# A change to a kernel

A Trainium2 kernel in raw Bass. Each change is traced through the code before it is run; then its result is given, and at the end why.

## The inputs

From the reference program:

~~~python
D_MODEL = 1024
BATCH = 1
SEQ = 1024
DEPTH = 2
GRID_W = 64
CTX_LEN = 256
EPS = 1e-6
ROPE_THETA = 10000.0
Q_BLOCK = 128
MIX_HALF = D_MODEL // 2
A_HEAD_DIM = 64
A_HEADS = MIX_HALF // A_HEAD_DIM
A_KV_HEADS = A_HEADS // 4
A_GROUP = A_HEADS // A_KV_HEADS
B_NOPE_DIM = 64
B_ROPE_DIM = 32
B_V_DIM = 64
B_HEADS = MIX_HALF // B_V_DIM
B_Q_RANK = D_MODEL // 4
B_KV_RANK = D_MODEL // 8
C_WIDTH = MIX_HALF
C_ORDER = 2
C_SHORT_K = 3
C_POS_EMB = 33
C_FILTER_HIDDEN = 64
C_DECAY_TARGET = 1e-2
C_DECAY_FRAC_SHORT = 0.3
C_DECAY_FRAC_LONG = 1.5
D_INNER = MIX_HALF
D_HEAD_DIM = 64
D_HEADS = D_INNER // D_HEAD_DIM
D_GROUPS = 2
D_STATE = 128
D_CONV_K = 3
D_CHUNK = 128
FF_HIDDEN = 4 * D_MODEL
A_SCALE = A_HEAD_DIM ** -0.5
B_SCALE = (B_NOPE_DIM + B_ROPE_DIM) ** -0.5
EVEN_KV_SIZES = (A_KV_HEADS * A_HEAD_DIM, A_KV_HEADS * A_HEAD_DIM, B_KV_RANK, B_ROPE_DIM)
EVEN_Q_SIZES = (A_HEADS * A_HEAD_DIM, B_Q_RANK)
EVEN_KV_COLS = sum(EVEN_KV_SIZES)
ODD_Z = D_INNER
~~~

The reference program's inputs, by name, type and shape:

~~~text
x: float32 [1, 1024, 1024]
c: float32 [1, 1024]
ctx: float32 [1, 256, 1024]
c_ctx: float32 [1024]
ada_w: float32 [2, 1024, 6144]
ada_b: float32 [2, 6144]
norm_g: float32 [2, 4, 1024]
ff_w1: float32 [2, 1024, 4096]
ff_w2: float32 [2, 4096, 1024]
at_w_in: float32 [1, 1024, 1184]
at_w_out: float32 [1, 1024, 1024]
ga_q_norm: float32 [1, 64]
ga_k_norm: float32 [1, 64]
ml_q_norm: float32 [1, 256]
ml_kv_norm: float32 [1, 128]
ml_w_q_up: float32 [1, 256, 768]
ml_w_kv_up: float32 [1, 128, 1024]
lc_w_in: float32 [1, 1024, 3088]
lc_w_out: float32 [1, 1024, 1024]
hy_short_w: float32 [1, 3, 1536]
hy_short_b: float32 [1, 1536]
hy_w1: float32 [1, 33, 64]
hy_b1: float32 [1, 64]
hy_w2: float32 [1, 64, 64]
hy_b2: float32 [1, 64]
hy_w3: float32 [1, 64, 2048]
hy_freq: float32 [1, 64]
hy_skip: float32 [1, 2, 512]
mb_conv_w: float32 [1, 3, 1024]
mb_conv_b: float32 [1, 1024]
mb_a_log: float32 [1, 2, 8]
mb_dt_bias: float32 [1, 2, 8]
mb_d_skip: float32 [1, 8]
mb_norm: float32 [1, 512]
~~~

## The kernel

This version passes the check below. Parts that the changes do not touch are left out, as marked.

~~~python
from contextlib import ExitStack, contextmanager
import math
import numpy as np
import concourse.bass as bass
from concourse import mybir
F32 = mybir.dt.float32
F32R = mybir.dt.float32r
ACT = mybir.ActivationFunctionType
ALU = mybir.AluOpType
AX = mybir.AxisListType
P = 128
D = 1024
KT = D // P
LAT, CTX = 1024, 256
TOK = LAT + CTX
CHUNKS = [(0, 512), (512, 512), (1024, 256)]
# ... lines 17 to 21 left out
BANK = 512
# ... lines 23 to 38 left out
FOLD = LAT // 2
# ... lines 40 to 46 left out
HALF = FOLD // 2
STAGES = []
def tile(nc, mem, name, shape, side="left", dtype=F32):
    return mem.enter_context(nc.sbuf_tensor(name, shape, dtype, side=side, allow_name_mangling=True))
def tile_r(nc, mem, name, shape, side="left"):
    return tile(nc, mem, name, shape, side, F32R)
@contextmanager
def stage(nc, names, also=()):
    STAGES.append(names)
    sems = [nc.alloc_semaphore(f"{n}_{len(STAGES)}") for n in names.split()]
    with ExitStack() as mem:
        yield mem, sems
    nc.clear_and_free_semaphores(sems + list(also))
    nc.all_engine_barrier(sem_only=True)
def vec(g, name, i=0, n=1):
    at = VEC[name][0] + i
    return g.vec[:, at:at + n]
# ... lines 64 to 66 left out
class Modulation:
    SLOTS = 3
    def __init__(self, nc, g, d, mem, sems, pieces, banks):
        self.g, self.w_in, self.order, self.banks = g, sems[:3], pieces, banks
        self.sel_in, self.made, self.copied, self.turned, self.biased, self.folded = sems[3:]
# ... lines 72 to 89 left out
        s, bank = i % self.SLOTS, self.banks[i % len(self.banks)]
# ... lines 91 to 133 left out
def opening(nc, g, d):
    RING, NEEDED = 4, 4
    spans = CHUNKS
    C = len(spans)
# ... lines 138 to 140 left out
    with stage(nc, names) as (mem, sems):
        cond_in, ones_in, vectors_in = sems[:3]
        x_in = sems[3:6]
        cond_ready, gain_ready, squared, used, logged, rstd, scaled, rounded, split, w_first = sems[6:16]
# ... lines 145 to 148 left out
        rs = tile(nc, mem, "rstd_x", [P, TOK])
        mod = lambda part, k, c: g.mod[:, 0, part, k, stream[c]:stream[c] + 1]
        AFTER = {6: 4, 9: 5, 12: 6, 15: 7, 18: 8, 21: 9}
        with nc.Block() as block:
            @block.sync
            def _(sp):
                def load_x(c):
                    a, n = spans[c]
                    sp.dma_start(x[:, :, a:a + n], d["x"][:, :, a:a + n]).then_inc(x_in[c], 16)
                sp.dma_start(g.cond[:], d["cond"]).then_inc(cond_in, 16)
                sp.dma_start(g.ones[:], d["ones"]).then_inc(ones_in, 16)
                load_x(0)
                ada.load(sp, 0)
                ada.load_selector(sp)
                sp.dma_start(g.vec[:], d["vec"]).then_inc(vectors_in, 16)
                sp.dma_start(g.ident[:], d["ident"]).then_inc(vectors_in, 16)
                for i in range(1, NEEDED):
                    ada.load(sp, i)
                load_x(1)
                load_x(2)
                for i in range(NEEDED, A):
                    ada.load(sp, i)
                for t in range(2):
                    sp.dma_start(g.first_raw[:, t], d["w_qk"][t]).then_inc(w_first, 16)
                sp.wait_ge(w_first, 32)
# ... lines 174 to 240 left out
            def _(dve):
# ... lines 242 to 247 left out
                LAG = 2
# ... lines 249 to 271 left out
    def __init__(self, nc, mem, sems, product, after, shape=(KT, P), own=None, made=0, brought=0, turn=0):
        self.raw_in, (self.rounded, self.split) = sems[:2], sems[2:]
        self.product, self.after = product, after
# ... lines 275 to 312 left out
def project_attention(nc, g, d, sc):
    TILES = 5
    units = [(t, a, n) for t in range(TILES) for a, n in CHUNKS]
    U = len(units)
    C = len(CHUNKS)
    names = "raw_in0 raw_in1 w_rounded w_split tabs_in product raw_out squared meaned logged rstd normed rotated halves roped res_rounded res_split stored0 stored1"
    names += " ada_in0 ada_in1 ada_in2 sel_in made copied turned biased folded"
    PIECES = (3, 0)
# ... lines 321 to 472 left out
def project_low(nc, g, d, sc, q_low, kv_low, up):
    C = len(CHUNKS)
    PIECES = (3, 0, 1, 2)
# ... lines 476 to 500 left out
            def _(sp):
                for t in range(2):
                    ring.load(sp, t, d["w_low"][:, PIECES[t]])
                for dst, src in ((up.cos[:], "cos_b"), (up.sin[:], "sin_b")):
                    sp.dma_start(dst, d[src]).then_inc(tabs_in, 16)
                for t in range(2, 4):
                    ring.load(sp, t, d["w_low"][:, PIECES[t]])
                for dst, src in ((up.wv, "w_v_up"), (up.wk, "w_k_up"), (up.wq, "w_q_up")):
                    sp.dma_start(dst[:], d[src]).then_inc(up_in, 16)
                sp.wait_ge(key_split, C)
                sp.dma_start(sc.kr_hi, key_hi[rows, :].bitcast(F32)).then_inc(key_stored, 16)
                sp.dma_start(sc.kr_lo, key_lo[rows, :].bitcast(F32)).then_inc(key_stored, 16)
                for j in range(KTILES):
                    sp.wait_ge(v_out, j + 1)
                    sp.dma_start(sc.v_a[:, j, :], vt[:, j % 2, :]).then_inc(v_stored[j % 2], 16)
                sp.wait_ge(up_in, 48)
                sp.wait_ge(key_stored, 32)
                for s in range(2):
                    sp.wait_ge(v_stored[s], 16 * (KTILES // 2))
# ... lines 520 to 632 left out
def project_up(nc, g, d, sc, q_low, kv_low, up):
# ... lines 634 to 640 left out
    kept = area[:].rearrange("p x s k n -> p (x s k n)")
# ... lines 642 to 648 left out
    C, BANKS, SLOTS, VS, RANKS = len(CHUNKS), 5, 3, 2, 8
    units = [(t, kind, i, a, n) for t, (kind, i) in enumerate(TILES) for a, n in CHUNKS]
# ... lines 651 to 657 left out
    for u, (t, kind, i, a, n) in enumerate(units):
# ... lines 659 to 676 left out
    with stage(nc, names) as (mem, sems):
        pair_in, leading_in, product, v_out, v_stored, rounded, turned, added, split = sems[:9]
# ... lines 679 to 688 left out
        with nc.Block() as block:
            @block.sync
            def _(sp):
# ... lines 692 to 708 left out
                for t in range(HERE):
                    sp.wait_ge(split, tile_split[t])
                    store(t)
                    if t < len(other):
                        dst, part = other[t]
# ... lines 714 to 767 left out
            def _(act):
                for j in range(KTILES):
                    act.wait_ge(product, j + 1)
                    act.activation(vres[:, j // VS, j % VS, :], g.ps[:, j % BANKS, :], ACT.Copy).then_inc(v_out, 1)
                def round_turned(u):
                    t, kind, i, a, n = units[u]
                    act.wait_ge(added, added_of[u])
                    act.activation(hi[t % SLOTS][:, a:a + n], res[:, added_of[u] % 2, 0:n], ACT.Copy).then_inc(rounded, 1)
                for u, (t, kind, i, a, n) in enumerate(units):
                    if t >= SLOTS and a == 0:
                        act.wait_ge(stored[t % SLOTS], stored_by[t - SLOTS])
                    if kind != "rope":
                        act.wait_ge(product, bank_of[u] + 1)
                        act.activation(hi[t % SLOTS][:, a:a + n], g.ps[:, bank_of[u] % BANKS, 0:n], ACT.Copy, scale=B_SCALE if kind == "nope" else 1.0).then_inc(rounded, 1)
                    if u and units[u - 1][1] == "rope":
                        round_turned(u - 1)
                    if u == ROWS_AFTER:
                        act.wait_ge(rowed, 1)
                        act.activation(heads.max_rows[:, 0, :], area[0:8, 0:P], ACT.Copy).then_inc(row_copied, 1)
# ... lines 787 to 816 left out
            def _(pool):
                for u, (t, kind, i, a, n) in enumerate(units):
                    if kind != "rope":
                        continue
                    r = added_of[u]
                    pool.wait_ge(turned, turned_of[u])
                    if r > 2:
                        pool.wait_ge(split, split_no[[w for w in range(U) if added_of[w] == r - 2 and units[w][1] == "rope"][0]])
                    pool.tensor_tensor(res[:, r % 2, 0:n], t1[:, r % 2, 0:n], t2[:, r % 2, 0:n], ALU.add).then_inc(added, 1)
def attention(nc, g, sc, out, w_next):
    PAIRS, RING, LAG, WIDE, CYCLE = 8, 5, 2, 512, 22
    BLOCKS = ((0, 512, 0, KTILES), (512, 512, 0, KTILES), (1024, 256, LAT // P, KTILES))
    B = len(BLOCKS)
    units = [(pair, b) for pair in range(PAIRS) for b in range(B)]
# ... lines 831 to 835 left out
    T_BANKS, S_BANK, V_BANK, ROW_BANK, SUM_BANK = (0, 1, 6), 2, 5, 7, 7
# ... lines 837 to 849 left out
        u, at = pair * B, pair * CYCLE
# ... lines 851 to 875 left out
    with stage(nc, names) as (mem, sems):
        w_in, w_rounded, w_split, late_stored, sems = *sems[:4], sems[4:]
# ... lines 878 to 889 left out
        with nc.Block() as block:
# ... lines 891 to 965 left out
            def _(pe):
                def scores_of(i):
# ... lines 968 to 974 left out
                    for h in range(2):
# ... lines 976 to 978 left out
                        dst = g.ps[:, T_BANKS[(2 * i + h) % 3], 0:nq]
# ... lines 980 to 1059 left out
            def _(act):
# ... lines 1061 to 1066 left out
                def exponents(i):
                    u, kt = slots[i]
                    nq = BLOCKS[units[u][1]][1]
                    if i >= RING:
                        act.wait_ge(valued, i - RING + 1)
                        act.wait_ge(added, added_by[i - RING + 1] if i - RING in first else added_by[i - RING])
                    for h in range(2):
                        act.wait_ge(scored, 2 * i + h + 1)
                        act.activation(pt[:, i % RING, h, 0:nq], g.ps[:, T_BANKS[(2 * i + h) % 3], 0:nq], ACT.Exp).then_inc(exped, 1)
# ... lines 1076 to 1129 left out
            def _(pool):
                for i, (u, kt) in enumerate(slots):
                    lo = BLOCKS[units[u][1]][2]
                    nq = BLOCKS[units[u][1]][1]
                    if kt == lo:
                        continue
                    pool.wait_ge(exped, 2 * i + 2)
                    if kt == lo + 1 and u >= 2:
                        pool.wait_ge(spread, u - 1)
                    total = acc[:, u % 2, :, 0:nq]
                    if kt > lo + 1:
                        pool.wait_ge(added, added_by[i] - 1)
                    old = total if kt > lo + 1 else pt[:, (i - 1) % RING, :, 0:nq]
                    pool.tensor_tensor(total, old, pt[:, i % RING, :, 0:nq], ALU.add).then_inc(added, 1)
def out_and_mlp(nc, g, src, w_out, w_ff, x_from, x_mid, x_to, layer, norm_to, tokens, ring, w_next=None, next_to=None, narrow_next=None, w_after=()):
    EIGHTHS, PIECES, HT, BANKS, TURNS, RING, SLOTS = 8, 8, 4, 6, 3, 3, 3
    SUM_OUT, SUM_X = 6, 7
    spans = chunks_of(tokens)
    C = len(spans)
    stream = [0 if a < LAT else 1 for a, n in spans]
    steps = [(c, None, t) for c in range(C) for t in range(KT)] + [(c, e, j) for c in range(C) for e in range(EIGHTHS) for j in range(PIECES)]
    NEXT, LAST = 12 if norm_to else 0, len(steps)
    steps = steps + [(None, "next", t) for t in range(NEXT)]
    N = len(steps)
    units = [(i, half) for i, (c, e, j) in enumerate(steps) for half in range(1 if e is None or (c is not None and j < HT) else 2)]
    unit_of = {x: u for u, x in enumerate(units)}
    through = [unit_of.get((i, 1), unit_of[i, 0]) + 1 for i in range(N)]
# ... lines 1157 to 1164 left out
    def at_step(c, e, j):
        return KT * C + (c * EIGHTHS + e) * PIECES + j
    JOBS = 2 * C
    chunk = [q % C for q in range(JOBS)]
# ... lines 1169 to 1174 stand in the diff
        where.setdefault(step, []).append(what)
    free = 0
    for q in range(JOBS):
        host = None if q < C or q == JOBS - 1 else chunk[q] + 1
        wide = 2 if host is not None and spans[host][1] < BANK else 1
        if q < C:
            spread = KT * q + KT + (q > 0)
            gate = spread if q == 0 else max(free, at_step(0, 0, 2))
            spread = gate if q == 0 else gate - 2
        else:
# ... lines 1185 to 1188 left out
            gate = spread + 2
        def beat(k):
            return k // 2 if q == 0 or beside_next[q] else wide * k
        put(spread_out_at, spread, q)
        put(root_out_at, spread + (q > 0), q)
# ... lines 1194 to 1200 stand in the diff
        if norms[q]:
            begin = last + 3
            put(spread_x_at, begin - 1, q)
            put(root_x_at, begin - (q == 0), q)
            for k in range(KT):
                at = begin + (k // 4 if q == 0 or beside_next[q] else wide * k)
                put(scale_at, at, (q, k))
                put(shift_at, at, (q, k))
                put(split_at, begin + (k + 2) // 4 if q == 0 or beside_next[q] else at + 2, (q, k))
            free = at + 3
# ... lines 1211 to 1223 stand in the diff
            w_lo.append(tile_r(nc, mem, "w_low", [P, KT, P])[:])
        raw = ring.raw if ring.raw is not None else [tile(nc, mem, "w_raw", [P, KT, P])[:] for _ in range(2)]
        MADE, BROUGHT = ring.made, ring.brought
        hid_hi, hid_lo = tile_r(nc, mem, "hid_high", [P, HT, BANK]), tile_r(nc, mem, "hid_low", [P, HT, BANK])
        hidden = tile(nc, mem, "hid_relu_and_square", [P, 4, BANK])
        relu, square = hidden[:, 0:2, :], hidden[:, 2:4, :]
        sq_out, sq_x = tile(nc, mem, "square_out", [P, 2, BANK]), tile(nc, mem, "square_x", [P, 2, BANK])
        acc_out, acc_x = tile(nc, mem, "squares_then_rstd_of_out", [P, 2, BANK]), tile(nc, mem, "squares_then_rstd_of_x", [P, BANK])
# ... lines 1232 to 1247 left out
        def loads_by(i):
            return 16 * len(range(BROUGHT + (i - BROUGHT) % 2, i + 1, 2))
        def of_chunk(q, k):
            a, n = spans[chunk[q]]
# ... lines 1252 to 1258 stand in the diff
        def source_no(c, k):
            return k + 1 if c == 0 else KT + (C - 1) * k + c
        def mod(which, part, q, k):
            s = stream[chunk[q]]
            return g.mod[:, which[0], part, k, s:s + 1]
        with nc.Block() as block:
            @block.sync
            def _(sp):
# ... lines 1267 to 1271 left out
                    sp.dma_start(raw[i % 2], piece(i)).then_inc(w_in[i % 2], 16)
                def load_x(q, k):
                    v = KT * (q - 1) + k
                    a, n = spans[chunk[q]]
# ... lines 1276 to 1289 stand in the diff
                        sp.dma_start(dst[:, k, a:a + n], out[:, k, a:a + n]).then_inc(x_stored[half], 16)
                for i in range(max(3, BROUGHT + 1)):
                    load_weights(i)
                for i in range(END):
# ... lines 1294 to 1302 left out
                    if 0 <= t < NEXT:
                        sp.wait_ge(convolved, t + 1)
                        sp.dma_start(next_to[:, t, :], next_res[:, t % 2, :]).then_inc(next_stored[t % 2], 16)
# ... lines 1306 to 1312 stand in the diff
            def _(pe):
                def bank_for(u):
                    if u >= BANKS:
# ... lines 1316 to 1321 left out
                        elif what == "next":
                            pe.wait_ge(next_out, count)
                        else:
                            pe.wait_ge(down_free, count)
                    return g.ps[:, u % BANKS, :]
# ... lines 1327 to 1336 stand in the diff
                        if q:
                            pe.wait_ge(scaled, KT * q)
                        pe.matmul(g.ps[:, SUM_X, 0:n], g.ones[:], acc_x[:, 0:n], start=True, stop=True).then_inc(spread_x, 1)
# ... lines 1340 to 1363 left out
                def down_units(i):
# ... lines 1365 to 1367 left out
                    order = [(0, range(HT)), (1, range(HT))]
                    if j == HT:
                        pe.wait_ge(hid_split, (c * EIGHTHS + e) * HT + HT - 1)
                        order = [(0, range(HT - 1)), (1, range(HT - 1)), (0, (HT - 1,)), (1, (HT - 1,))]
# ... lines 1372 to 1507 left out
            def _(dve):
# ... lines 1509 to 1517 left out
                def split_norm(q, k):
# ... lines 1519 to 1521 left out
                    dve.scalar_tensor_tensor(out=low[:, k, b:b + m], in0=turn[:, v % TURNS, 0:m], scalar=mod(norms[q], norms[q][2], q, k),
                                             in1=high[:, k, b:b + m], op0=ALU.add, op1=ALU.subtract).then_inc(split, 1)
                def gate_out(q, k):
                    b, m = spans[chunk[q]]
                    if k == 0:
# ... lines 1527 to 1533 stand in the diff
                        elif k == 0:
                            dve.wait_ge(x_first, 16 * KT)
                        dve.wait_ge(gated, KT * q + k + 1)
                        dve.tensor_tensor(out[:, k, b:b + m], out[:, k, b:b + m], x_tile(q, k), ALU.add).then_inc(x_added, 1)
# ... lines 1538 to 1565 left out
                for i in range(END):
# ... lines 1567 to 1591 left out
                    elif i < N and e is not None:
                        for half in range(2):
# ... lines 1594 to 1597 left out
                            if e == 0:
                                dve.tensor_copy(out[:, m, a:a + n], g.ps[:, u % BANKS, 0:n]).then_inc(down_free, 1)
                            else:
                                dve.tensor_tensor(out[:, m, a:a + n], out[:, m, a:a + n], g.ps[:, u % BANKS, 0:n], ALU.add).then_inc(down_free, 1)
            @block.gpsimd
# ... lines 1603 to 1609 stand in the diff
                    if k > 1:
                        pool.wait_ge(added_out, v)
                    pool.tensor_tensor(acc_out[:, q % 2, 0:n], acc_out[:, q % 2, 0:n], sq_out[:, v % 2, 0:n], ALU.add).then_inc(added_out, 1)
                for i in range(END):
# ... lines 1614 to 1619 stand in the diff
                            pool.wait_ge(x_in[v % RING], 16 * (v // RING + 1))
                            pool.wait_ge(gated, KT * q + k + 1)
                            pool.tensor_tensor(out[:, k, b:b + m], out[:, k, b:b + m], x_tile(q, k), ALU.add).then_inc(x_added, 1)
                    for q, k in square_x_at.get(i, ()):
# ... lines 1624 to 1632 left out
def project_mamba(nc, g, d, high, low, xbc, gate, dt, adt, f):
    TILES, Z_TILES, BANKS = 8, 4, 4
    units = [(t, a, n) for t in range(TILES) for a, n in CHUNKS]
    zunits = [(t, a, n) for t in range(Z_TILES) for a, n in CHUNKS[:2]]
    U, C = len(units), len(CHUNKS)
    WIDE = LAT + CTX + 4
# ... lines 1639 to 1663 left out
            def _(sp):
                for t in range(TILES + Z_TILES):
                    ring.load(sp, t, d["w_xbc"][t] if t < TILES else d["w_z"][t - TILES])
                    if t == 2:
                        for copy in range(2):
                            sp.dma_start(w1[0:33, copy, :], d["hy_w1"]).then_inc(loaded, 16)
                            sp.dma_start(w2[first, copy, :], d["hy_w2"]).then_inc(loaded, 16)
                    if t == TILES:
                        sp.wait_ge(conv, TILES - 1)
                        sp.dma_start(zt[0:33], d["positions"]).then_inc(positions_in, 16)
# ... lines 1674 to 1827 left out
def scan_states(nc, g, d, xbc, dt, adt, out, f):
    CH, H, HD, G = P, 8, 64, 2
    LATC, NC = LAT // CH, TOK // CH
    fwd = list(range(LATC, NC)) + list(range(LATC))
    bwd = list(range(NC - 1, LATC - 1, -1)) + list(range(LATC - 1, -1, -1))
    units = [(dr, c) for pair in zip(fwd, bwd) for dr, c in enumerate(pair)]
    U = len(units)
    ys = [u for u, (dr, c) in enumerate(units) if c < LATC]
    Y = {u: i for i, u in enumerate(ys)}
    first_y = {}
    for u in ys:
        first_y.setdefault(units[u][1], u)
# ... lines 1840 to 1871 stand in the diff
        dec = tile(nc, mem, "decay_source", [P, 2, NC, H])
        whole = tile(nc, mem, "decay_chunk", [P, NC, 2, H])
        au = tile(nc, mem, "adt_spread", [P, 2, H, CH])
# ... lines 1875 to 1883 left out
        ACS, OFF, SEG, GRAM, STATE, Y_BANK = 0, 1, 2, 4, 5, 6
        acs_ps, off_ps = (g.ps[:, x, :].rearrange("p (j l) -> p j l", l=CH) for x in (ACS, OFF))
        seg_ps = g.ps[:, SEG:SEG + 2, :].rearrange("p b (h l) -> p (b h) l", l=CH)
        by_head = lambda ap, shape: ap.unsqueeze(2).to_broadcast(shape)
        NY = len(ys)
        SMALL = NC * H
# ... lines 1890 to 1895 stand in the diff
                sp.dma_start(f.decay_sin[:], d["decay_sin"]).then_inc(decays_in, 16)
# ... lines 1897 to 1902 stand in the diff
                        pe.matmul(g.ps[:, STATE, dr * SMALL:(dr + 1) * SMALL].rearrange("p (c h) -> p c h", h=H), strict[:, dr, :], adt[:, :, 8 * dr:8 * dr + 8], start=True, stop=True)
                    pe.matmul(g.ps[:, STATE, 2 * SMALL:4 * SMALL], g.ones[:], adt[:].rearrange("p c h -> p (c h)"), start=True, stop=True).then_inc(small, 1)
                def running_sums(i):
                    dr, c = units[ys[i]]
                    pe.wait_ge(spread, H * (i + 1))
                    if i >= 1:
                        pe.wait_ge(acs_read, i)
                    for b in range(2):
                        mm = pe.matmul(acs_ps[64 * b:64 * b + 64], g.ones[:, 0:64], au[:, i % 2, b:H:2, :], start=True, stop=True)
                    mm.then_inc(sums, 1)
                    if i >= 1:
                        pe.wait_ge(seg_exp, i)
                    for b in range(2):
                        mm = pe.matmul(g.ps[:, SEG + b, :], strict[:, dr, :], au[:, i % 2, 4 * b:4 * b + 4, :].rearrange("p h l -> p (h l)"), start=True, stop=True)
# ... lines 1917 to 1922 stand in the diff
                    for grp in range(G):
                        mm = pe.matmul(g.ps[:, STATE, grp * 256:(grp + 1) * 256], bt[:, c, grp * P:(grp + 1) * P],
                                       xw[:, u % 2, 4 * grp:4 * grp + 4, :].rearrange("p h x -> p (h x)"), start=True, stop=True)
                    mm.then_inc(state_product, 1)
                def gram_of(i):
                    c = units[ys[i]][1]
                    tok = slice(c * CH, (c + 1) * CH)
                    if i >= 1:
                        pe.wait_ge(masked, i)
                    for grp in range(G):
                        at = grp * CH
                        mm = pe.matmul(g.ps[:, GRAM, at:at + CH], xbc[:, 4 + grp, tok], xbc[:, 6 + grp, tok], start=True, stop=True)
                    mm.then_inc(gram, 1)
                def outputs(i):
# ... lines 1937 to 1942 stand in the diff
                        pe.wait_ge(y_summed, i - 1)
                    for h in range(H):
                        dst = g.ps[64 * (h % 2):64 * (h % 2) + 64, Y_BANK + i % 2, (h // 2) * CH:(h // 2 + 1) * CH]
                        pe.matmul(dst, xd[:, i % 2, h, :], seg[:, i % 2, h, :], start=True, stop=True)
                    if i >= 1:
                        pe.wait_ge(off_scaled, i)
                    for j in range(H // 2):
# ... lines 1950 to 1968 stand in the diff
                    dr, c = units[ys[i]]
                    if i >= 2:
                        act.wait_ge(sums, 2 * (i - 1))
                    for h in range(H):
                        act.activation(au[:, i % 2, h, :], tri[:, dr, :], ACT.Copy, scale=adt[:, c, 8 * dr + h:8 * dr + h + 1]).then_inc(spread, 1)
                def exponents(i):
                    act.wait_ge(sums, 2 * i + 1)
                    if i >= 2:
                        act.wait_ge(off_scaled, i - 1)
                    act.activation(ea[:, i % 2], acs_ps, ACT.Exp).then_inc(acs_read, 1)
                    act.wait_ge(sums, 2 * i + 2)
# ... lines 1980 to 2002 stand in the diff
                        pool.wait_ge(taps_in, 32)
                        rows = slice(0, P)
                        for o in range(2):
                            ahead, behind = f.w3[rows, (2 * o) * W_HY:(2 * o + 1) * W_HY], f.w3[rows, (2 * o + 1) * W_HY:(2 * o + 2) * W_HY]
                            pool.tensor_tensor(f.both[rows, o, 0, :], ahead, behind, ALU.add).then_inc(paired_w, 1)
                            pool.tensor_tensor(f.both[rows, o, 1, :], ahead, behind, ALU.subtract).then_inc(paired_w, 1)
            @block.vector
            def _(dve):
                def weigh(u):
# ... lines 2012 to 2017 stand in the diff
                    dr, c = units[ys[i]]
                    grouped = [P, G, H // G, CH]
                    dve.wait_ge(gram, i + 1)
                    g2 = g.ps[:, GRAM, 0:G * CH].rearrange("p (g l) -> p g l", g=G)
                    dve.tensor_tensor(gm[:, i % 2], g2, tri[:, dr, :].unsqueeze(1).to_broadcast([P, G, CH]), ALU.mult).then_inc(masked, 1)
# ... lines 2023 to 2026 left out
                def update_state(u):
                    dr, c = units[u]
# ... lines 2029 to 2043 left out
                def y_read(i):
                    c = units[ys[i]][1]
                    diag = g.ps[:, Y_BANK + i % 2, :].rearrange("p (t l) -> p t l", l=CH)
                    dve.wait_ge(off_scaled, i + 1)
                    dve.tensor_tensor(off[:, i % 2], diag, off[:, i % 2], ALU.add).then_inc(y_summed, 1)
                    dve.wait_ge(y_summed, i + 1)
# ... lines 2050 to 2059 stand in the diff
                dve.memset(st[:], 0.0).then_inc(cleared, 1)
                dve.wait_ge(cleared, 1)
                dve.wait_ge(decayed, 2)
                for dr in range(2):
# ... lines 2064 to 2092 left out
def hyena_spectra(nc, g, d, f, y_to, z_from):
# ... lines 2094 to 2096 left out
    with stage(nc, names) as (mem, sems):
        tables_in, taps, row_taps, weighed, row_weighed, paired, row_paired, row_put, folded, product, read_out, halved, joined = sems[:13]
        stored = sems[13:16]
        gated, squared, square_used, logged, rstd, normed, y_stored, z_in, cleared, z_folded = sems[16:]
# ... lines 2101 to 2106 left out
        y, gate, z, fold = f.y, f.gate, f.z, f.fold
# ... lines 2108 to 2112 left out
        w3, both, dec, dec_sin = f.w3, f.both, f.decay, f.decay_sin
# ... lines 2114 to 2337 left out
    at = (2 + t) * KT * P
    return f.fold_memory[:, at:at + KT * P].rearrange("p (k n) -> p k n", k=KT)
def long_convs(nc, g, d, f, u3_src, y_src, w_next):
# ... lines 2341 to 2343 left out
    with stage(nc, names) as (mem, sems):
# ... lines 2345 to 2357 left out
        WIDE = FOLD + 1
# ... lines 2359 to 2374 left out
        with nc.Block() as block:
            @block.sync
            def _(sp):
                for o in range(ORD):
# ... lines 2379 to 2382 left out
                    for n in range(2 * FT):
# ... lines 2384 to 2390 left out
                        if w in (3, 4):
                            at, kept = factor[w - 3]
# ... lines 2393 to 2512 left out
            def _(pool):
                for v in range(ORD * CT):
                    e, fs, s = eb[:, v % 2, :], fb[:, v % 2, :], sym[:, v % 2, :]
                    pool.wait_ge(sym_out, 2 * (v + 1))
                    if v >= 2:
                        pool.wait_ge(times, 2 * (v - 1))
                    pool.tensor_tensor(s[:, 0:HALF], e[:, 0:HALF], e[:, HALF:FOLD], ALU.add).then_inc(e_made, 1)
                    pool.tensor_tensor(s[:, FOLD:HALF:-1], e[:, 0:HALF], e[:, HALF:FOLD], ALU.subtract).then_inc(e_made, 1)
                    pool.tensor_copy(s[:, HALF:HALF + 1], fs[:, 0:1]).then_inc(e_made, 1)
            @block.vector
            def _(dve):
                for o in range(ORD):
# ... lines 2525 to 2564 left out
                    for ct in range(CT):
# ... lines 2566 to 2593 left out
                        kept = factor[o][1][:, ct, :]
# ... lines 2595 to 2607 left out
        g.ps = mem.enter_context(nc.psum_tensor("psum", [P, 8, BANK], F32))
        g.vec = sb("small_vectors", [P, NVEC])
        g.ident = sb("identity", [P, P])
        g.ones = sb("all_ones", [P, P])
# ... lines 2612 to 2638 left out
    sc.heads.mem = ExitStack()
# ... lines 2640 to 2653 left out
def layer_1(nc, g, d, sc):
# ... lines 2655 to 2657 left out
    with ExitStack() as mixer:
        xbc = tile(nc, mixer, "xbc", [P, 8, TOK], "right")
# ... lines 2660 to 2665 left out
            f.gate = tile(nc, memory, "gate", [P, 4, LAT], "right")[:]
# ... lines 2667 to 2732 left out
def hyena_tables():
# ... lines 2734 to 2743 left out
    order = np.concatenate([np.arange(0, HALF, 2), np.arange(1, HALF, 2), np.arange(FOLD, HALF, -2), np.arange(FOLD - 1, HALF, -2)])
# ... lines 2745 to 2773 left out
def lay_out(i):
# ... lines 2775 to 2811 left out
    def put(name, cols, at=0):
        v[:cols.shape[0], VEC[name][0] + at:VEC[name][0] + at + cols.shape[1]] = cols
    put("ada_b", np.repeat(feature_tiles(i["ada_b"]), 2, axis=1))
    put("norm_g", np.repeat(feature_tiles(i["norm_g"]), 2, axis=1))
    put("gain_k", np.tile(i["ga_k_norm"][0], 2)[:, None])
    put("gain_q", np.tile(i["ga_q_norm"][0], 2)[:, None])
# ... lines 2818 to 2824 left out
    put("d_skip", feature_tiles(np.repeat(i["mb_d_skip"][0], 64)))
    put("mb_norm", feature_tiles(i["mb_norm"][0]))
    put("dt_bias", np.tile(i["mb_dt_bias"][0].reshape(1, 16), (P, 1)))
    put("a_log", np.tile(i["mb_a_log"][0].reshape(1, 16), (P, 1)))
    put("hy_b1", np.tile(i["hy_b1"][0], 2)[:, None])
    put("hy_b2", np.tile(i["hy_b2"][0], 2)[:, None])
    put("freq", np.tile(i["hy_freq"][0], 2)[:, None])
# ... lines 2832 to 2847 left out
~~~

## The check

Each version is built for the chip and then run in the instruction-level simulator with its race detector on. The run must end, and the outputs must be finite and agree with the reference within bounds. A version can fail by a data race, a semaphore race, a deadlock, NaN or inf, wrong values, a read of memory that it has not written, or a refusal by the build. The simulator fills memory that was never written with NaN and refuses most reads of bytes that still belong to an earlier tile. The race detector takes semaphore waits and drains, with what follows from them, as order. Queue order serves between TensorE's matmuls and transposes, except in the row-tile case below; on another engine it does not order a compute instruction's write after an earlier compute instruction's read, whatever the distance. It also counts as data races, when nothing orders them, two engines on one PSUM bank and 32-partition quadrant, reads included; two matmuls from different row tiles of one tiling mode into one bank and quadrant; and two Pool instructions in which different Q7 cores both read or both write the same 16 partitions, the cores being counted from each operand's start partition. A wait on an engine's compute instruction covers its earlier compute instructions. Most reads of SBUF or PSUM bytes last written under another tensor's name are refused, padding included.

## Change 1, to the kernel above

~~~diff
--- before.py
+++ after.py
@@ -1169,6 +1169,7 @@
     gates = [(layer, GATE_A) if q < C else (layer, GATE_M) for q in range(JOBS)]
     norms = [(layer, SCALE_M, SHIFT_M) if q < C else norm_to for q in range(JOBS)]
     quick = [q in (0, JOBS - 1) for q in range(JOBS)]
+    closing = [not NEXT and q == JOBS - 1 for q in range(JOBS)]
     beside_next = [NEXT > 0 and q == JOBS - 1 for q in range(JOBS)]
     load_at, square_at, spread_out_at, root_out_at, gate_at, store_at, square_x_at, spread_x_at, root_x_at, scale_at, shift_at, split_at = ({} for _ in range(12))
     def put(where, step, what):
@@ -1194,7 +1195,7 @@
         for k in range(KT):
             put(gate_at, gate + beat(k), (q, k))
             put(square_x_at, gate + beat(k) + 1, (q, k))
-            put(load_at, 0 if q == 0 else gate - 3 if k < RING else gate + beat(k - RING) + (0 if beside_next[q] else 2), (q, k))
+            put(load_at, 0 if q == 0 else gate - 3 if k < RING or closing[q] else gate + beat(k - RING) + (0 if beside_next[q] else 2), (q, k))
         last = gate + beat(KT - 1)
         put(store_at, last + 2, q)
         free = last + 1
@@ -1211,13 +1212,13 @@
     END = max(max(list(split_at) + list(store_at)) + 1, N + 1)
     names = ("w_in0 w_in1 w_rounded w_split src_rounded src_split product copied squared_out added_out spread_out logged_out rstd_out "
              "x_in0 x_in1 x_in2 x_first gated x_added x_stored0 x_stored1 squared_x added_x spread_x logged_x rstd_x scaled shifted split "
-             "up_free hid_squared hid_rounded hid_split down_free next_out stepped convolved next_stored0 next_stored1")
+             "up_free hid_squared hid_rounded hid_split down_free next_out stepped convolved next_stored0 next_stored1 x_last")
     with stage(nc, names) as (mem, sems):
         w_in, x_in, x_first, x_stored = sems[0:2], sems[13:16], sems[16], sems[19:21]
         w_rounded, w_split, src_rounded, src_split, product, copied, squared_out, added_out, spread_out, logged_out, rstd_out = sems[2:13]
         gated, x_added = sems[17:19]
-        (squared_x, added_x, spread_x, logged_x, rstd_x, scaled, shifted, split, up_free, hid_squared, hid_rounded, hid_split, down_free, next_out, stepped, convolved) = sems[21:-2]
-        next_stored = sems[-2:]
+        (squared_x, added_x, spread_x, logged_x, rstd_x, scaled, shifted, split, up_free, hid_squared, hid_rounded, hid_split, down_free, next_out, stepped, convolved) = sems[21:-3]
+        next_stored, x_last = sems[-3:-1], sems[-1]
         w_hi, w_lo = list(ring.high), list(ring.low)
         while len(w_hi) < SLOTS:
             w_hi.append(tile_r(nc, mem, "w_high", [P, KT, P])[:])
@@ -1252,7 +1253,7 @@
             return out[:, k, a:a + n]
         def x_tile(q, k):
             n = spans[chunk[q]][1]
-            if q == 0:
+            if q == 0 or closing[q]:
                 first = [relu[:, 0, :], relu[:, 1, :], square[:, 0, :], square[:, 1, :]] + [stream_in[:, s, :] for s in range(RING)] + [turn[:, 0, :]]
                 return first[k][:, 0:n]
             return stream_in[:, (KT * (q - 1) + k) % RING, 0:n]
@@ -1276,14 +1277,24 @@
                     if q == 0:
                         sp.dma_start(x_tile(q, k), x_from[:, k, a:a + n]).then_inc(x_first, 16)
                         return
-                    sp.wait_ge(x_added, KT + max(0, v - RING + 1))
+                    if closing[q]:
+                        sp.wait_ge(x_added, KT * q)
+                        sp.wait_ge(hid_split, C * EIGHTHS * HT)
+                    else:
+                        sp.wait_ge(x_added, KT + max(0, v - RING + 1))
                     if q >= C and k == 0:
                         for half in range(2):
                             sp.wait_ge(x_stored[half], 16 * (q - C + 1))
-                    sp.dma_start(x_tile(q, k), (x_from if q < C else x_mid)[:, k, a:a + n]).then_inc(x_in[v % RING], 16)
+                    sp.dma_start(x_tile(q, k), (x_from if q < C else x_mid)[:, k, a:a + n]).then_inc(x_first if closing[q] else x_in[v % RING], 16)
                 def store_x(q):
                     a, n = spans[chunk[q]]
                     dst = x_mid if q < C else x_to
+                    if closing[q]:
+                        for p in range(HT):
+                            sp.wait_ge(x_last, p + 1)
+                            sp.wait_ge(x_added, KT * q + p + 1)
+                            sp.dma_start(dst[:, 2 * p:2 * p + 2, a:a + n], out[:, 2 * p:2 * p + 2, a:a + n]).then_inc(x_stored[p % 2], 16)
+                        return
                     for half in range(2):
                         k = slice(HT * half, HT * half + HT)
                         sp.wait_ge(x_added, KT * q + HT * half + HT)
@@ -1306,7 +1317,7 @@
                 if w_after:
                     sp.wait_ge(w_in[(N + 1) % 2], loads_by(N + 1))
                 for s in range(2):
-                    sp.wait_ge(x_stored[s], 16 * JOBS)
+                    sp.wait_ge(x_stored[s], 16 * (JOBS + sum(closing)))
                     if NEXT:
                         sp.wait_ge(next_stored[s], 16 * (NEXT // 2))
             @block.tensor
@@ -1327,10 +1338,14 @@
                 def spread_sums(i):
                     for q in spread_out_at.get(i, ()):
                         n = spans[chunk[q]][1]
-                        pe.wait_ge(added_out, (KT - 1) * (q + 1))
+                        pe.wait_ge(added_out, (KT - 1) * (q + 1) - closing[q])
                         if q:
                             pe.wait_ge(gated, KT * q)
-                        pe.matmul(g.ps[:, SUM_OUT, 0:n], g.ones[:], acc_out[:, q % 2, 0:n], start=True, stop=True).then_inc(spread_out, 1)
+                        mm = pe.matmul(g.ps[:, SUM_OUT, 0:n], g.ones[:], acc_out[:, q % 2, 0:n], start=True, stop=not closing[q])
+                        if closing[q]:
+                            pe.wait_ge(squared_out, KT * JOBS)
+                            mm = pe.matmul(g.ps[:, SUM_OUT, 0:n], g.ones[:], sq_out[:, ((KT - 1) * JOBS - 1) % 2, 0:n], start=False, stop=True)
+                        mm.then_inc(spread_out, 1)
                     for q in spread_x_at.get(i, ()):
                         n = spans[chunk[q]][1]
                         pe.wait_ge(added_x, (KT - 1) * (q + 1))
@@ -1527,7 +1542,13 @@
                         dve.wait_ge(rstd_out, q + 1)
                     dve.scalar_tensor_tensor(out=out[:, k, b:b + m], in0=out[:, k, b:b + m], scalar=mod(gates[q], gates[q][1], q, k),
                                              in1=g.ps[:, SUM_OUT, 0:m], op0=ALU.mult, op1=ALU.mult).then_inc(gated, 1)
-                    if quick[q]:
+                    if closing[q]:
+                        if k % 2:
+                            if k == 1:
+                                dve.wait_ge(x_first, 32 * KT)
+                            dve.wait_ge(gated, KT * q + k + 1)
+                            dve.tensor_tensor(out[:, k, b:b + m], out[:, k, b:b + m], x_tile(q, k), ALU.add).then_inc(x_added, 1)
+                    elif quick[q]:
                         v = KT * (q - 1) + k
                         if q:
                             dve.wait_ge(x_in[v % RING], 16 * (v // RING + 1))
@@ -1603,7 +1624,7 @@
             def _(pool):
                 def add_square_of_out(q, k):
                     n = spans[chunk[q]][1]
-                    if k == 0:
+                    if k == 0 or (closing[q] and k == KT - 1):
                         return
                     v = (KT - 1) * q + k - 1
                     pool.wait_ge(squared_out, KT * q + k + 1)
@@ -1614,6 +1635,12 @@
                     for q, k in square_at.get(i, ()):
                         add_square_of_out(q, k)
                     for q, k in gate_at.get(i, ()):
+                        if closing[q] and k % 2 == 0:
+                            b, m = spans[chunk[q]]
+                            if k == 0:
+                                pool.wait_ge(x_first, 32 * KT)
+                            pool.wait_ge(gated, KT * q + k + 1)
+                            pool.tensor_tensor(out[:, k, b:b + m], out[:, k, b:b + m], x_tile(q, k), ALU.add).then_inc(x_last, 1)
                         if not quick[q]:
                             b, m = spans[chunk[q]]
                             v = KT * (q - 1) + k
@@ -1840,32 +1867,17 @@
     xt = tile(nc, out.mem, "x_tokens", [P, NC, H * HD])
     bt = tile(nc, out.mem, "b_tokens", [P, NC, G * P])
     tri = tile(nc, out.mem, "triangles", [P, 2, P])
-    with stage(nc, "tri_in turned read_out") as (mem, (tri_in, turned, read_out)):
-        jobs = [(c, kind) for c in range(NC) for kind in range(2)]
-        with nc.Block() as block:
-            @block.sync
-            def _(sp):
-                sp.dma_start(tri[:], d["triangles"]).then_inc(tri_in, 16)
-                sp.wait_ge(tri_in, 16)
-            @block.tensor
-            def _(pe):
-                for i, (c, kind) in enumerate(jobs):
-                    if i >= 4:
-                        pe.wait_ge(read_out, i - 3)
-                    for t in range(4 if kind == 0 else 2):
-                        mm = pe.transpose(g.ps[:, i % 4, t * P:(t + 1) * P], xbc[:, 4 * kind + t, c * CH:(c + 1) * CH], g.ident[:])
-                    mm.then_inc(turned, 1)
-            @block.scalar
-            def _(act):
-                for i, (c, kind) in enumerate(jobs):
-                    act.wait_ge(turned, i + 1)
-                    dst = xt[:, c, :] if kind == 0 else bt[:, c, :]
-                    act.activation(dst, g.ps[:, i % 4, 0:dst.shape[1]], ACT.Copy).then_inc(read_out, 1)
+    order = list(dict.fromkeys(c for dr, c in units))
+    EARLY = 4
+    early = [(c, kind) for c in order[0:EARLY] for kind in range(2)]
+    late = [(c, kind) for c in order[EARLY:] for kind in range(3)]
+    rows_by = {c: 2 * m + 1 if m < EARLY else 2 * EARLY + 3 * (m - EARLY) + 2 for m, c in enumerate(order)}
+    all_by = {c: 2 * m + 2 if m < EARLY else 2 * EARLY + 3 * (m - EARLY) + 3 for m, c in enumerate(order)}
     names = ("strict_made small decayed decay_dt spread sums acs_read seg_exp weighted x_dt off_scaled gram masked attended "
-             "state_product kept state y_product y_summed y_out cleared y_started taps_in decays_in paired_w")
+             "state_product kept state y_product y_summed y_out cleared y_started taps_in decays_in paired_w tri_in turned read_out")
     with stage(nc, names) as (mem, sems):
         (strict_made, small, decayed, decay_dt, spread, sums, acs_read, seg_exp, weighted, x_dt, off_scaled, gram, masked, attended,
-         state_product, kept, state, y_product, y_summed, y_out, cleared, y_started, taps_in, decays_in, paired_w) = sems
+         state_product, kept, state, y_product, y_summed, y_out, cleared, y_started, taps_in, decays_in, paired_w, tri_in, turned, read_out) = sems
         HL = [P, H, CH]
         HX = [P, H, HD]
         strict = tile(nc, mem, "triangles_strict", [P, 2, P])
@@ -1890,6 +1902,7 @@
         with nc.Block() as block:
             @block.sync
             def _(sp):
+                sp.dma_start(tri[:], d["triangles"]).then_inc(tri_in, 16)
                 for copy in range(2):
                     sp.dma_start(f.w3[64 * copy:64 * copy + 64, :], d["hy_w3"]).then_inc(taps_in, 16)
                 sp.dma_start(f.decay[:], d["decay"]).then_inc(decays_in, 16)
@@ -1897,6 +1910,23 @@
                 sp.wait_ge(decays_in, 32)
             @block.tensor
             def _(pe):
+                def turn_early(c):
+                    for j, (at, kind) in enumerate(early):
+                        if at != c:
+                            continue
+                        if j >= 2:
+                            pe.wait_ge(read_out, j - 1)
+                        for t in range(4 if kind == 0 else 2):
+                            mm = pe.transpose(g.ps[:, Y_BANK + j % 2, t * P:(t + 1) * P], xbc[:, 4 * kind + t, c * CH:(c + 1) * CH], g.ident[:])
+                        mm.then_inc(turned, 1)
+                def turn_late(j):
+                    if j >= len(late):
+                        return
+                    c, kind = late[j]
+                    pe.wait_ge(read_out, len(early) + j)
+                    for t in range(2):
+                        mm = pe.transpose(g.ps[:, GRAM, (2 + t) * P:(3 + t) * P], xbc[:, 2 * kind + t, c * CH:(c + 1) * CH], g.ident[:])
+                    mm.then_inc(turned, 1)
                 def small_sums():
                     pe.wait_ge(strict_made, 1)
                     for dr in range(2):
@@ -1917,6 +1947,7 @@
                     mm.then_inc(sums, 1)
                 def state_products(u):
                     dr, c = units[u]
+                    pe.wait_ge(read_out, all_by[c])
                     pe.wait_ge(weighted, u + 1)
                     if u >= 1:
                         pe.wait_ge(state, u)
@@ -1937,6 +1968,8 @@
                     u = ys[i]
                     dr = units[u][0]
                     c = units[u][1]
+                    if i == 0:
+                        pe.wait_ge(read_out, len(early))
                     pe.wait_ge(attended, i + 1)
                     pe.wait_ge(x_dt, i + 1)
                     if i >= 2:
@@ -1950,19 +1983,27 @@
                         mm = pe.matmul(off_ps[:, j, :], st[:, dr, (u // 2) % 2, 2 * j:2 * j + 2, :].rearrange("p h x -> p (h x)"),
                                        xbc[:, 6 + j // (H // 4), c * CH:(c + 1) * CH], start=True, stop=True)
                     mm.then_inc(y_product, 1)
+                turn_early(order[0])
                 small_sums()
+                turn_early(order[1])
+                gram_of(0)
                 pe.wait_ge(decayed, 2)
-                gram_of(0)
-                running_sums(0)
                 for u in range(U):
                     state_products(u)
+                    if u < EARLY - 2:
+                        turn_early(order[2 + u])
+                    if u == EARLY - 2:
+                        running_sums(0)
                     if u in Y:
                         i = Y[u]
                         if i + 1 < NY:
                             running_sums(i + 1)
+                        turn_late(3 * i)
                         outputs(i)
+                        turn_late(3 * i + 1)
                         if i + 1 < NY:
                             gram_of(i + 1)
+                        turn_late(3 * i + 2)
             @block.scalar
             def _(act):
                 def spread_adt(i):
@@ -1980,23 +2021,51 @@
                     if i >= 2:
                         act.wait_ge(y_product, i - 1)
                     act.activation(seg[:, i % 2], seg_ps, ACT.Exp).then_inc(seg_exp, 1)
-                spread_adt(0)
+                def read_early(c):
+                    for j, (at, kind) in enumerate(early):
+                        if at == c:
+                            act.wait_ge(turned, j + 1)
+                            dst = xt[:, c, :] if kind == 0 else bt[:, c, :]
+                            act.activation(dst, g.ps[:, Y_BANK + j % 2, 0:dst.shape[1]], ACT.Copy).then_inc(read_out, 1)
+                def read_late(j):
+                    if j >= len(late):
+                        return
+                    c, kind = late[j]
+                    act.wait_ge(turned, len(early) + j + 1)
+                    dst = bt[:, c, :] if kind == 2 else xt[:, c, kind * 2 * P:(kind + 1) * 2 * P]
+                    act.activation(dst, g.ps[:, GRAM, 2 * P:4 * P], ACT.Copy).then_inc(read_out, 1)
+                def start_y(i):
+                    if i >= LATC:
+                        return
+                    c = units[ys[i]][1]
+                    for t in range(4):
+                        act.activation(y[:, t, c * CH:(c + 1) * CH], xbc[:, t, c * CH:(c + 1) * CH], ACT.Copy, scale=vec(g, "d_skip", t)).then_inc(y_started, 1)
+                read_early(order[0])
                 act.wait_ge(small, 1)
                 act.activation(dec[:].rearrange("p d c h -> p (d c h)"), g.ps[:, STATE, 0:2 * SMALL], ACT.Exp).then_inc(decayed, 1)
                 act.activation(whole[:].rearrange("p c d h -> p (c d h)"), g.ps[:, STATE, 2 * SMALL:4 * SMALL], ACT.Exp).then_inc(decayed, 1)
+                read_early(order[1])
+                act.wait_ge(tri_in, 16)
+                spread_adt(0)
+                read_early(order[2])
+                read_early(order[3])
                 spread_adt(1)
-                for t in range(4):
-                    act.activation(y[:, t, :], xbc[:, t, 0:LAT], ACT.Copy, scale=vec(g, "d_skip", t)).then_inc(y_started, 1)
+                start_y(0)
                 for i in range(NY):
                     exponents(i)
+                    read_late(3 * i)
                     if i + 2 < NY:
                         spread_adt(i + 2)
+                    read_late(3 * i + 1)
+                    start_y(i + 1)
+                    read_late(3 * i + 2)
             @block.gpsimd
             def _(pool):
                 for i, u in enumerate(ys):
                     dr, c = units[u]
                     if i >= 2:
                         pool.wait_ge(y_product, i - 1)
+                    pool.wait_ge(read_out, rows_by[c])
                     xh = xt[:, c, :].rearrange("p (h x) -> p h x", x=HD)
                     pool.tensor_tensor(xd[:, i % 2], xh, by_head(dt[:, c, 8 * dr:8 * dr + 8], HX), ALU.mult).then_inc(x_dt, 1)
                     if i == 1:
@@ -2012,6 +2081,7 @@
                     dr, c = units[u]
                     if u >= 2:
                         dve.wait_ge(state_product, u - 1)
+                    dve.wait_ge(read_out, rows_by[c])
                     xh = xt[:, c, :].rearrange("p (h x) -> p h x", x=HD)
                     dve.tensor_tensor(xw[:, u % 2], xh, by_head(dec[:, dr, c, :], HX), ALU.mult).then_inc(weighted, 1)
                 def scale_and_mask(i):
@@ -2050,10 +2120,11 @@
                     src = off[:, i % 2]
                     dst = y[:, :, c * CH:(c + 1) * CH]
                     if first_y[c] == ys[i]:
-                        dve.wait_ge(y_started, 4)
+                        dve.wait_ge(y_started, 4 * (i + 1))
                     else:
                         dve.wait_ge(y_out, Y[first_y[c]] + 1)
                     dve.tensor_tensor(dst, dst, src, ALU.add).then_inc(y_out, 1)
+                dve.wait_ge(tri_in, 16)
                 for dr in range(2):
                     made = dve.tensor_tensor(strict[:, dr, :], g.ones[:], tri[:, dr, :], ALU.subtract)
                 made.then_inc(strict_made, 1)
~~~

### Trace

1. The diff, in order.
 - `closing` list: true for the last job when `NEXT` is 0.
 - `load_at`: all eight loads of a closing job move to `gate - 3`.
 - One semaphore, `x_last`, and shifted slices of `sems`.
 - `x_tile`: a closing job uses the relu, square, stream_in and turn slots.
 - SP loads and stores: waits on `x_added`, `hid_split`, `x_last`; increments of `x_first`, `x_stored`.
 - PE `spread_sums`: two matmuls into SUM_OUT, the second from `sq_out`.
 - DVE and Pool share the closing residual add, odd and even k.
 - `scan_states`: the separate transposing stage goes. Its work moves into the main stage, early jobs through banks 6 and 7, late jobs through columns 256 to 511 of GRAM (bank 4). `y` is started per chunk, and new waits stand on `read_out`, `tri_in`, `y_started`.

2. Semaphore slices. The names run w_in0 (0) to rstd_out (12), x_in (13-15), x_first 16, gated 17, x_added 18, x_stored 19-20, sixteen names at 21-36, next_stored 37-38, x_last 39. `sems[21:-3]` gives 16 names and `sems[-3:-1]` gives two. This agrees.

3. Closing loads, for C = 2 and JOBS = 4 (q = 3). Does the DMA overwrite slots still in use? SP waits `x_added >= 24`, all additions of jobs 0 to 2, so every stream_in slot has been read. `hid_split >= 2*8*4 = 64` covers the last hidden tile, and the split comes after relu, squaring and rounding. The turn slot was last used for the norms of q < C, whose split values feed the up matmuls before that. The list `first` has 4+3+1 = 8 entries. `x_first` goes from 128 to 256, matching `32 * KT`; the earlier wait for 128 lies behind `x_added >= 24`, so the late loads cannot satisfy it. This closes.

4. Closing adds and stores. DVE increments `x_added` for k = 1, 3, 5, 7, giving 25 to 28; Pool increments `x_last` for k = 0, 2, 4, 6. Store p waits `x_last >= p+1` and `x_added >= 24+p+1`, exactly columns 2p and 2p+1. `x_stored[s]` gets 3 earlier and 2 closing stores, 16*5, which equals `16 * (JOBS + 1)`. Both adders wait on `gated`. Whether the `square_x_at` handlers skip a job without a norm stands in left-out lines.

5. Closing sum. Pool skips k = 7, so `added_out` ends at 27, as `(KT-1)*4 - 1` asks. The k = 7 square has v = 27, slot 1; `((KT-1)*JOBS-1) % 2` is 1. PE waits `squared_out >= 32`. The second matmul has `start=False` over the columns that the first wrote, so by the Trainium skill's PSUM page it accumulates. This closes.

6. Chunk order in `scan_states`. Units 0.. have chunks 8,9,9,8,0,7,1,6,2,5,..., so `order` = 8,9,0,7,1,6,2,5,3,4. `early` has 8 jobs and `late` 18. Chunk 1 (m = 4) has `rows_by` 10 and `all_by` 11: late kinds 0 and 1 are the x halves, kind 2 is b. `xbc[:, 2*kind+t]` gives tiles 0-1, 2-3, 4-5. This agrees.

7. Early jobs. Banks 6 and 7 alternate; job j >= 2 waits `read_out >= j-1`, which is the read of job j-2. `outputs(0)` waits `read_out >= 8` before writing bank 6. ACT reads chunk 8, waits `small`, makes `decayed`, then reads chunk 9; PE turns 8, does `small_sums`, turns 9, then waits `decayed`. No cycle appears. `strict` waits on `tri_in` through DVE, and ACT waits on `tri_in` before `spread_adt(0)`.

8. `y`: `start_y(i)` writes the chunk of `ys[i]` for i = 0 to 7, which are chunks 0,7,1,6,2,5,3,4, each at its first use. `y_started >= 4*(i+1)` matches.

9. Slot order of late jobs. Chunk `order[m]` is turned in PE's iteration u = m and first used at u = m+2. PE at u = 4: `running_sums(1)`, `turn_late(0)`, `outputs(0)`, `turn_late(1)`, `gram_of(1)`, `turn_late(2)`. ACT at i = 0: `exponents(0)`, `read_late(0)`, `spread_adt(2)`, `read_late(1)`, `start_y(1)`, `read_late(2)`. Each `read_late` is met by an issued turn. Where DVE issues `weigh(6)` (read_out 10) is in left-out lines, so a block there is not decided.

10. Bank 4. Who else uses it while late jobs run? `gram_of(1)` writes columns 0:256 and increments `gram` to 2. DVE's `scale_and_mask(1)` is printed whole up to its mask: it waits only `dve.wait_ge(gram, i + 1)` and reads `g.ps[:, GRAM, 0:G * CH]`, on all partitions. Straight after `gram_of(1)` PE runs `turn_late(2)`, whose wait is `read_out >= 8+2`, ACT's read of late job 1. That wait implies nothing about `masked >= 2`. So PE writes columns 256:512 of bank 4 while DVE may read columns 0:256.

11. Does disjointness of columns help? The Trainium skill's PSUM page says that two engines on one bank and quadrant collide even on disjoint columns, reads against reads included, and that the hardware does not arbitrate. The check counts it as a race. It does not help.

12. Could DVE have been ordered after the turn by an earlier wait in its queue? A wait for `state_product >= 6`, from `state_products(5)`, would cover `turn_late(2)` on PE. Whether DVE does that before the mask is in left-out lines.

13. ACT is the harder half. `read_late(2)` reads bank 4 after `turned >= 11`. For the mask to come first, `turn_late(2)` or ACT would have to wait on `masked` or on something that follows it; neither does. For the read to come first, DVE must observe ACT past `read_late(2)`. The printed DVE waits reach only earlier ACT work: `y_started >= 8` is `start_y(1)`, which ACT issues before `read_late(2)`, and `weigh(6)` needs `read_out` 10, one short of the 11 that `read_late(2)` makes.

14. Could the order come through PE? PE learns of `exponents(1)`, behind `read_late(2)`, in `running_sums(2)`, by waiting `seg_exp >= 2`. The `sums` increments made there go to ACT. PE's next work for DVE is `outputs(1)`, which waits `attended >= 2` and so presumably the mask itself. `state_products(6)`, which waits `all_by` = 11, is later still. Only a direct DVE wait on `seg_exp` or `acs_read` ahead of the mask would order it; the printed mask has none, and any earlier one would sit in left-out lines. The same shape recurs for i = 0 to 5.

15. Weighing. The closing-job changes and the early transposes count out correctly. The late transposes put a third user, ACT, and unguarded PE writes into the GRAM bank that DVE reads. The first unguarded pair is met at the gram masks and late jobs from u = 4 on. A block around `weigh` remains possible but unshown. The forecast is a PSUM bank conflict reported as a data race.

Verdict before the run: it fails with a data race (chance of passing: 14 in 100).

### Result

The version failed with a data race.

~~~text
PsumBankConflict: PSUM bank conflict (core 0): PE WRITE(psum) and the earlier DVE READ(psum) both use PSUM bank 4, partitions 0-31, and nothing orders them: the earlier instruction is DVE instruction #1314 and engine PE is only synchronized with DVE instructions through #1313.
Prior Instruction I-21240 : DVE TensorTensor wait:S[gram_8]>=1 out=[dt.float32@gram_masked_20207_set:[[512, 128], [1, 256]]] in=[dt.float32@psum_set+2048:[[4096, 128], [1, 256]], dt.float32@triangles_20197_set:[[256, 128], [0, 2], [1, 128]]] op=AluOpType.mult  update:S[masked_8]++1
Current Instruction I-20295 :  PE Matmult wait:S[read_out_8]>=8 out=[dt.float32@psum_set+2304:[[4096, 128], [1, 128]]] in=[dt.float32@identity_50_set:[[128, 128], [1, 128]], dt.float32@xbc_18994_set+128:[[10240, 128], [1, 128]]] start_tensor_calc=True stop_tensor_calc=True is_transpose=True tile_size=(128, 128) tile_position=(0, 0) 
~~~

## Trying a fix

The DVE line waits `gram` >= 1 and reads psum+2048, bank 4 columns 0-255: `scale_and_mask(0)`. The PE line waits `read_out` >= 8 and writes psum+2304, column 256: `turn_late(0)`, issued before `outputs(0)` waits `attended`. Step 10 found this hazard one mask later, at `turn_late(2)`. The added late turns never wait on `masked`. Recounting bank 4 shows another slip: `gram_of(i + 1)` follows `turn_late(3 * i + 1)` without awaiting ACT's read, and `read_late(3 * i + 2)` can meet mask i+1. The repair must serialize mask i, turns and reads 3i to 3i+2, then gram i+1. Waits on PE supply every edge, because PE issues both kinds of write; ACT inherits the order through `turned` and DVE through `gram`.

~~~diff
--- before.py
+++ after.py
@@ -1924,4 +1924,5 @@
                         return
                     c, kind = late[j]
+                    pe.wait_ge(masked, j // 3 + 1)
                     pe.wait_ge(read_out, len(early) + j)
                     for t in range(2):
@@ -1961,4 +1962,5 @@
                     if i >= 1:
                         pe.wait_ge(masked, i)
+                        pe.wait_ge(read_out, len(early) + min(3 * i, len(late)))
                     for grp in range(G):
                         at = grp * CH
@@ -2002,7 +2004,7 @@
                         outputs(i)
                         turn_late(3 * i + 1)
+                        turn_late(3 * i + 2)
                         if i + 1 < NY:
                             gram_of(i + 1)
-                        turn_late(3 * i + 2)
             @block.scalar
             def _(act):
~~~

Each late turn follows its mask, and gram i+1 follows all three reads, so bank 4 has one user at a time. `read_out` stops at 26, which the `min` matches. ACT reaches `read_late(3 * i + 2)` without needing gram i+1: `spread_adt(i + 2)` needs only `running_sums(i + 1)`, issued earlier. The left-out DVE order around `weigh` could still block, and the closing job of `out_and_mlp` may not have run yet. Passing is likelier than not. Chance of passing: 77 in 100.

The patched version passed the check.

The run confirms that the waits and the moved turn pass the check together; none was tested alone, and the patched version was not run on a chip. They cure the fault: the overlap of `gram_of(i + 1)` with the late reads, which they remove, was itself a conflict on bank 4. "The repair must serialize" is too strong: as far as bank 4 goes, `turn_late(3 * i + 2)` could instead stay after `gram_of(i + 1)` and wait for mask i+1; whether the left-out DVE order allows that wait is not shown. "Waits on PE supply every edge" omits the reordered turn: in the old order `gram_of(i + 1)` would wait for a read whose turn PE issues only after it. "`spread_adt(i + 2)` needs only `running_sums(i + 1)`" is one call too late: its wait is `sums` >= 2 * (i + 1), each call makes two increments, and so `running_sums(i)` is enough.

## Why change 1 failed

The deciding rule, from the check's statement and the Trainium skill's PSUM page, is that two engines on one bank and quadrant collide even in disjoint columns. Before the change, the transposes had a stage of their own, closed by `nc.all_engine_barrier`, and `gram_of` waited on `masked`. By that page an overlap on a chip raises an error and can return wrong reads; not run.

The trace in hindsight. The trace's forecast was right. Step 10 decided it, with step 11 dismissing disjoint columns. The pair it traced was one mask later than the reported one, by the same mechanism.

False: step 1, "all eight loads of a closing job move to `gate - 3`". With `RING` = 3, k = 0 to 2 were there already, so five move. Also false: step 14, "Only a direct DVE wait on `seg_exp` or `acs_read` ahead of the mask would order it". `read_late(2)` itself raises `read_out` to 11, so a DVE wait on `read_out` >= 11 would order it as well.

Steps 4, 9 and 12 rested partly on left-out lines; step 14 guessed that `attended` implies the mask. The first result settles the doubt whether GRAM is guarded, for the reported pair only. Step 13's ACT read of GRAM was not reported; the patched version keeps that read and orders it before the next gram. Its pass also shows that the left-out DVE order around `weigh`, which step 15 left open, does not block there.

To carry over. When work is moved into spare columns of a live PSUM bank, check that each new write and read is ordered with every other engine's access to the same bank and 32-partition quadrant, including the first trip before the old guard (`masked`) is reached.
